# A change to a kernel

A Trainium2 kernel in raw Bass. Each change is traced through the code before it is run; then its result is given, and at the end why.

## The inputs

From the reference program:

~~~python
D_MODEL = 1024
BATCH = 1
SEQ = 512
DEPTH = 1
D_ATTN = 512
HEAD_DIM = 64
N_ATTN_HEADS = D_ATTN // HEAD_DIM
D_CONV = D_MODEL - D_ATTN
N_CONV_GROUPS = D_CONV // 64
CONV_WIDTH = 3
Q_BLOCK = 128
D_IN_PROJ = 3 * D_ATTN + 3 * D_CONV
N_GROUPS = 4
EXPERTS_PER_GROUP = 8
N_EXPERTS = N_GROUPS * EXPERTS_PER_GROUP
TOP_K_IN_GROUP = 2
D_EXPERT = 256
DEEPNORM_ALPHA = (2.0 * DEPTH) ** 0.25
DEEPNORM_BETA = (8.0 * DEPTH) ** -0.25
N_ADA = 6
LN_EPS = 1e-5
kernel_name = "hybrid_stickbreak_shortconv_hmoe_deepnorm_adaln"
_drawn_inputs = setup_inputs
def setup_inputs(seed: int = 0) -> dict:
    key = jax.random.key(seed)
    ks = jax.random.split(key, 20)
    f32 = jnp.float32
    d = D_MODEL
    x = jax.random.normal(ks[0], (BATCH, SEQ, d), f32)
    c = jax.random.normal(ks[1], (BATCH, d), f32)
    w_ada = jax.random.normal(ks[2], (DEPTH, d, N_ADA * d), f32) * (0.1 * d ** -0.5)
    ada_noise = 0.01 * jax.random.normal(ks[3], (DEPTH, N_ADA, d), f32)
    gate_bias = jnp.array([0.0, 0.0, 1.0, 0.0, 0.0, 1.0], f32)[None, :, None]
    b_ada = (ada_noise + gate_bias).reshape(DEPTH, N_ADA * d)
    w_in = jax.random.normal(ks[4], (DEPTH, d, D_IN_PROJ), f32) * d ** -0.5
    conv_w = jax.random.normal(ks[5], (DEPTH, CONV_WIDTH, D_CONV), f32) * CONV_WIDTH ** -0.5
    w_out = jax.random.normal(ks[6], (DEPTH, d, d), f32) * (d ** -0.5 * DEEPNORM_BETA)
    ln1_g = 1.0 + 0.01 * jax.random.normal(ks[7], (DEPTH, d), f32)
    ln1_b = 0.01 * jax.random.normal(ks[8], (DEPTH, d), f32)
    w_router_group = jax.random.normal(ks[9], (DEPTH, d, N_GROUPS), f32) * d ** -0.5
    b_router_group = 0.01 * jax.random.normal(ks[10], (DEPTH, N_GROUPS), f32)
    w_router_expert = jax.random.normal(ks[11], (DEPTH, d, N_EXPERTS), f32) * d ** -0.5
    b_router_expert = 0.01 * jax.random.normal(ks[12], (DEPTH, N_EXPERTS), f32)
    w_gate = jax.random.normal(ks[13], (DEPTH, N_EXPERTS, d, D_EXPERT), f32) * d ** -0.5
    w_up = jax.random.normal(ks[14], (DEPTH, N_EXPERTS, d, D_EXPERT), f32) * d ** -0.5
    w_down = jax.random.normal(ks[15], (DEPTH, N_EXPERTS, D_EXPERT, d), f32) \
        * (D_EXPERT ** -0.5 * DEEPNORM_BETA)
    ln2_g = 1.0 + 0.01 * jax.random.normal(ks[16], (DEPTH, d), f32)
    ln2_b = 0.01 * jax.random.normal(ks[17], (DEPTH, d), f32)
    return {"x": x, "c": c, "w_ada": w_ada, "b_ada": b_ada, "w_in": w_in,
            "conv_w": conv_w, "w_out": w_out, "ln1_g": ln1_g, "ln1_b": ln1_b,
            "w_router_group": w_router_group, "b_router_group": b_router_group,
            "w_router_expert": w_router_expert, "b_router_expert": b_router_expert,
            "w_gate": w_gate, "w_up": w_up, "w_down": w_down,
            "ln2_g": ln2_g, "ln2_b": ln2_b}
def setup_inputs(seed=0):
    import zlib
    import numpy as np
    out = dict(_drawn_inputs(seed))
    spreads = {}
    factors = {'ln1_g': 4.21,
     'ln1_b': 4.394,
     'b_router_group': 8.0,
     'b_router_expert': 7.73,
     'ln2_g': 5.714,
     'ln2_b': 5.744}
    for name, (base, spread) in spreads.items():
        noise = np.random.default_rng([zlib.crc32(name.encode()), seed]).standard_normal(out[name].shape)
        drawn = base * np.exp(spread * noise) if base else spread * noise
        out[name] = __import__('jax').numpy.asarray(drawn.astype(out[name].dtype))
    for name, factor in factors.items():
        out[name] = (out[name] * factor).astype(out[name].dtype)
    return out
~~~

## The kernel

This version passes the check below. Parts that the changes do not touch are left out, as marked.

~~~python
from contextlib import ExitStack
import concourse.bass as bass
from concourse import mybir
F32 = mybir.dt.float32
BF16 = mybir.dt.bfloat16
I32 = mybir.dt.int32
U32 = mybir.dt.uint32
ALU = mybir.AluOpType
ACT = mybir.ActivationFunctionType
AX = mybir.AxisListType.X
P = 128
D = 1024
T = 512
KC = D // P
TC = T // P
DA = 512
HD = 64
# ... lines 18 to 21 left out
NE = NG * EPG
# ... lines 23 to 29 left out
SLOTS = 64
HALF = NE // 2
NPAIR = NE // 2
NOVB = 16
NOVP = NOVB // 2
NCOL = NPAIR + NOVP
GU_RING, DN_RING, X_RING, Y_RING = 8, 6, 3, 2
# ... lines 37 to 54 left out
OVT = 256
# ... lines 56 to 59 left out
def layer_kernel(nc, x, c, w_ada, b_ada, w_in, conv_w, w_out, ln1_g, ln1_b, w_router_group,
# ... lines 61 to 63 left out
    with ctx:
        base = (nc.sbuf_base + 31) // 32 * 32
        def at(name, shape, off, dt=F32):
            return nc.alloc_sbuf_tensor_at(name, shape, dt, offset=base + off)
        def sem(name):
            return ctx.enter_context(nc.semaphore(name))
        KB = 1024
        EXP_B = 24 * KB
        PAIR1, PAIR2, REST = 48 * KB, 96 * KB, 144 * KB
# ... lines 73 to 101 left out
        rows = [at(f"rows_{n}", [P, D], REST + (16 + 4 * k) * KB) for k, n in enumerate(("gate1", "b2", "a2", "gate2"))]
        gate1r, b2r, a2r, gate2r = rows
        ysb = [at(f"ysb{n}", [P, D], REST + o * KB) for n, o in enumerate((20, 24))]
# ... lines 105 to 110 stand in the diff
        norm2 = at("norm2", [1, 2, D], 0)
        slot_id = at("slot_id", [P, TC, 2, P], EXP_B + 8 * KB)
# ... lines 113 to 120 stand in the diff
        def sm(name, shape, dt=F32):
            n = 1
            for s in shape[1:]:
                n *= s
            o = small[0]
            small[0] += (n * (2 if dt == BF16 else 4) + 31) // 32 * 32
            return at(name, shape, o, dt)
        ident = sm("ident", [P, P])
        ones = sm("ones", [P, P])
        before = sm("before", [P, P], BF16)
        ones_b = sm("ones_b", [P, P], BF16)
        iota = sm("iota", [P, P])
        silu_sb = [sm(f"silu_sb{n}", [P, P]) for n in range(2)]
        hid = [sm(f"hid{n}", [P, P]) for n in range(2)]
        slot_tok = sm("slot_tok", [P, NCOL], I32)
        slot_row = sm("slot_row", [P, NCOL], I32)
        flag = sm("flag", [P, 1], I32)
        blk_exp = sm("blk_exp", [P, NOVB], I32)
        wk = sm("wk", [P, 2, TC])
        mh = sm("mh", [P, 1])
        last_row = sm("last_row", [P, 1])
# ... lines 142 to 148 left out
        var_e = sm("var_e", [P, 2 * TC])
        rstd = sm("rstd", [P, 2 * TC])
        neg_mean = sm("neg_mean", [P, TC + 3])
# ... lines 152 to 157 stand in the diff
        hidT = [at("hidT0", [P, P], REST + 56 * KB + 512), at("hidT1", [P, P], REST + 56 * KB + 1024)]
        rt = [REST + 20 * KB]
        def rtm(name, shape, dt=F32):
            n = 1
            for s in shape[1:]:
                n *= s
            o = rt[0]
            rt[0] += n * (2 if dt == BF16 else 4)
            assert rt[0] <= REST + 28 * KB
            return at(name, shape, o, dt)
# ... lines 168 to 170 left out
        g_idx, e_idx = rtm("g_idx", [P, TC, 8], U32), rtm("e_idx", [P, TC, 8], U32)
        not_g = rtm("not_g", [P, TC, NG])
        t32 = rtm("t32", [P, TC, NE])
        oh = rtm("oh", [P, 2, TC, NE], BF16)
# ... lines 175 to 181 stand in the diff
        sc = rtm("sc", [P, 20, 2, TC])
        ps = ctx.enter_context(nc.psum_tensor("ps", [P, 8, 512], F32))
        flat = ps.rearrange("p b n -> p (b n)")
        h2_dram = nc.dram_tensor("h2_dram", [T, D], F32, kind="Internal").ap()
        x1_dram = nc.dram_tensor("x1_dram", [T, D], F32, kind="Internal").ap()
        y_dram = nc.dram_tensor("y_dram", [2 * T, D], F32, kind="Internal").ap()
# ... lines 188 to 196 left out
        ld_dn = [sem(f"ld_dn{n}") for n in range(DN_RING)]
# ... lines 198 to 204 stand in the diff
        scattered = [sem(f"scattered{n}") for n in range(Y_RING)]
# ... lines 206 to 222 left out
        mb_done, pos_done, hot_done, tab_done, slots_ready = (
            sem("mb_done"), sem("pos_done"), sem("hot_done"), sem("tab_done"), sem("slots_ready"))
# ... lines 225 to 228 left out
        xe_done, xe_ev, gu_done, silu_done, hid_done = (
            sem("xe_done"), sem("xe_ev"), sem("gu_done"), sem("silu_done"), sem("hid_done"))
# ... lines 231 to 237 stand in the diff
        def wait(eng, s, n):
# ... lines 239 to 265 left out
        def expert(n):
            return n // 2 + n % 2 * HALF
# ... lines 268 to 283 left out
        X1_BY_DVE = (3, 2)
        TURN = 256
        def x1_held(i):
            return flat[:, 4 * 512:6 * 512] if i == 3 else flat[:, 0:D]
        GATE_BANK = (2, 6)
        ROWS_AT = 2 * 512
        def down_bank(n):
            return 2 if n == NE - 1 else 7
        def h2T_of(i):
            return h2T[i == 2]
        TAIL = (2, 3, 1, 0)
        def sum_bank(i):
            return 2 * TAIL.index(i)
# ... lines 297 to 300 left out
        def _(sp):
# ... lines 302 to 330 left out
            for what in SEQ:
# ... lines 332 to 339 left out
                src = w_ada[0].rearrange("(p k) n -> p k n", k=KC) if kind == "ada" else \
# ... lines 341 to 388 left out
            sp.wait_ge(x1_last, 2 + 2 * len(X1_BY_DVE))
# ... lines 390 to 404 left out
            with sp.If(more > 0):
                with sp.Fori(0, NOVP) as j:
                    sp.wait_ge(dn_done, NE + 2 * j)
                    for e in range(2):
                        ex = sp.value_load(blk_exp[0:1, bass.ds(j + e * NOVP, 1)], min_val=0, max_val=NE - 1)
                        for g, w in enumerate((w_gate, w_up)):
                            sp.dma_start(w_gu[e][:, g], w[0, bass.ds(ex, 1)].rearrange("o (p k) f -> p (o k) f", k=KC)
                                         ).then_inc(ov_ld, 16)
# ... lines 413 to 427 stand in the diff
                sp.dma_start(out_rows[i], x1_back[:, i]).then_inc(st_out, 16)
            for n in range(2):
                cols = slice(n * 512, (n + 1) * 512)
                sp.wait_ge(fin_done[0], n + 1)
                sp.dma_start(out_rows[0][:, cols], x1_back[:, 0, cols]).then_inc(st_out, 16)
            sp.wait_ge(st_out, 16 * (TC + 1))
        @block.gpsimd
        def _(pool):
            g = nc.gpsimd
            g.memset(b24[:], 0.0).then_inc(fills, 1)
            g.memset(ident[:], 0.0).then_inc(fills, 1)
            g.memset(ones[:], 1.0).then_inc(fills, 1)
# ... lines 440 to 492 left out
            def x1_rows(i):
# ... lines 494 to 497 left out
                g.tensor_tensor(xs[:, i], xs[:, i], b1r[:], ALU.add).then_inc(x1_done, 1)
# ... lines 499 to 502 left out
            def scatter(j, buf, sem_done):
# ... lines 504 to 509 stand in the diff
                g.tensor_tensor(shift_n[:, n:n + 1], neg_mean[:, n:n + 1], rstd[:, n:n + 1], ALU.mult).then_inc(shift_done, 1)
# ... lines 511 to 523 left out
            pool.wait_ge(x1_last, 2 + len(X1_BY_DVE))
            g.memset(xg[1][:], 0.0).then_inc(xg_clear, 1)
# ... lines 526 to 531 stand in the diff
                if j + X_RING < NPAIR:
                    n = rows_buffer(j + X_RING)
                    pool.wait_ge(gu_done, 2 * j + 2)
# ... lines 535 to 538 left out
                if j == NPAIR - 3:
                    pool.wait_ge(gu_done, NE - 6)
                    g.iota(slot_id[:], [[2 * P, TC], [1, 2], [2, P]], base=0, channel_multiplier=0,
                           allow_small_or_imprecise_dtypes=True).then_inc(slot_ids, 1)
                pool.wait_ge(y_ev, 2 * j + 2)
# ... lines 544 to 546 left out
            with pool.If(more > 0):
                pool.wait_ge(xe_done, NPAIR)
# ... lines 549 to 556 stand in the diff
            inv_std(TC + 3)
            pool.wait_ge(n2_ev, 4)
            pool.wait_ge(divided, 1)
            g.tensor_tensor(x1_back[:, 2], x1_back[:, 2], g2r[:], ALU.mult).then_inc(pool_did, 1)
            inv_std(TC + 1)
            pool.wait_ge(pool_did, 2)
            g.tensor_tensor(x1_back[:, 2], x1_back[:, 2], bb2r[:], ALU.add).then_inc(fin_done[2], 1)
            inv_std(TC)
        @block.scalar
        def _(act):
# ... lines 567 to 570 left out
            act.dma_start(b_rows[0:2 * KC, :], b_ada[0][0:2 * D].rearrange("(r p) -> r p", p=P)).then_inc(ld_br1, 16)
# ... lines 572 to 575 left out
            for k in range(KC):
                act.wait_ge(xt_done, k + 1)
                s.copy(hT[:, k], ps[:, GRP, :]).then_inc(xt_ev, 1)
            for n in range(16):
                act.wait_ge(proj_done, n + 1)
                src = ps[:, n % 8]
                if n < 4:
                    s.mul(qT[:, n], src, HD ** -0.5).then_inc(proj_ev, 1)
# ... lines 584 to 667 left out
            act.wait_ge(x1_last, 2 + 2 * len(X1_BY_DVE))
            def xe_copy(j):
                act.wait_ge(xe_done, j + 1)
                s.copy(xT[turned_buffer(j)].rearrange("p k t -> p (k t)"), flat[:, ROWS_AT:ROWS_AT + D]).then_inc(xe_ev, 1)
            def hid_t(y, e):
# ... lines 673 to 675 left out
                s.copy(hidT[e][:], ps[:, GATE_BANK[e], TURN:TURN + P]).then_inc(tr_ev, 1)
            def silu(y, e):
                act.wait_ge(gu_done, y + 1)
                if not isinstance(y, int) or y >= 2:
                    act.wait_ge(hid_done, y - 1)
                s.activation(silu_sb[e][:], ps[:, GATE_BANK[e], 0:P], ACT.Silu).then_inc(silu_done, 1)
            def norm_rows():
                for n in range(4):
                    act.wait_ge(n2_done, n + 1)
                    s.copy((g2r, bb2r)[n // 2][:, n % 2 * 512:(n % 2 + 1) * 512], ps[:, (3, GATE_BANK[1])[n % 2]]).then_inc(n2_ev, 1)
            def pair(j):
                if j == NPAIR - 3:
                    act.wait_ge(gu_done, NE - 6)
# ... lines 689 to 692 left out
                silu(2 * j, 0)
# ... lines 694 to 699 stand in the diff
            x_first = xT[turned_buffer(0)]
            act.wait_ge(xe_half, 1)
            s.copy(x_first[:, 0:KC // 2].rearrange("p k t -> p (k t)"), ps[:, 2]).then_inc(xe_half_ev, 1)
            act.wait_ge(xe_done, 1)
            s.copy(x_first[:, KC // 2:].rearrange("p k t -> p (k t)"), ps[:, 3]).then_inc(xe_ev, 1)
# ... lines 705 to 709 left out
            with act.If(more > 0):
                with act.Fori(0, NOVP) as j:
                    act.wait_ge(xe_done, NPAIR + j + 1)
                    s.copy(xT[2].rearrange("p k t -> p (k t)"), flat[:, ROWS_AT:ROWS_AT + D]).then_inc(xe_ev, 1)
                    for e in range(2):
                        act.wait_ge(gu_done, NE + 2 * j + e + 1)
# ... lines 716 to 723 stand in the diff
            s.mul(neg_mean[:, TC + 2:TC + 3], tile_total[:, 0:1], -1.0 / D).then_inc(totals, 1)
            act.wait_ge(totals, 2)
            s.activation(x1_back[:, 2], flat[:, 0:D], ACT.Square, bias=neg_mean[:, TC + 2:TC + 3],
# ... lines 727 to 732 left out
        def _(dve):
            w = nc.vector
            count = [0]
            def did(ins):
                count[0] += 1
                ins.then_inc(dve_did, 1)
            def settle():
                dve.wait_ge(dve_did, count[0])
            def link(ins):
                did(ins)
                settle()
# ... lines 744 to 755 left out
            def ada_col_chunk(c):
# ... lines 757 to 759 left out
                for k in range(1, KC):
                    if k == KC // 2:
                        dve.wait_ge(ld_ada[c][1], 32)
                    ins = w.scalar_tensor_tensor(out=acc, in0=ada_in[c][:, k], scalar=csil[:, 3, k:k + 1], in1=acc,
# ... lines 764 to 883 left out
            def choose(first, n):
# ... lines 885 to 909 left out
                w.tensor_tensor(mb[:, tiles], oh[:, 0, tiles], oh[:, 1, tiles], ALU.add).then_inc(mb_done, 1)
# ... lines 911 to 915 left out
            dve.wait_ge(logit_done, TC)
            choose(TC - 1, 1)
            gsum, gprob = sc[:, 2, 1], sc[:, 1, 1]
            kc8 = lambda t: t.rearrange("p k c -> p (k c)")
            ot = oh_t.rearrange("p k c e -> p (k c e)")
            MO = T // SLOTS - 1
            def pick(dst, per_expert):
                link(w.tensor_tensor(oh_t[:], oh[:], per_expert, ALU.mult))
# ... lines 924 to 933 stand in the diff
            def slots_of(tab, first, n):
# ... lines 935 to 939 left out
            pos, blk0, over, rowv, beyond, q2, colo, tmp = (sc[:, n] for n in range(5, 13))
            high_part = lem.rearrange("p c e -> p (c e)")
            for part, vals in enumerate((lowv, highv)):
                did(w.tensor_tensor(colhot[:, :, part], oh.rearrange("p k c e -> p (k c) e"),
                                    kc8(vals[:]).unsqueeze(2).to_broadcast([P, 8, NE]), ALU.mult))
            dve.wait_ge(pos_done, 1)
            pick(pos, ps[:, 5, 0:TC * NE].rearrange("p (c e) -> p c e", c=TC).unsqueeze(1).to_broadcast([P, 2, TC, NE]))
            w.tensor_tensor(rowhot[:, :, 0:SLOTS], kc8(pos).unsqueeze(2).to_broadcast([P, 8, SLOTS]),
                            iota[:, 0:SLOTS].unsqueeze(1).to_broadcast([P, 8, SLOTS]), ALU.is_equal).then_inc(hot_done, 1)
            w.tensor_tensor(g4[:, 0], lg[:, :, 0:NG], g_top[:, :, 0:1].to_broadcast([P, TC, NG]), ALU.subtract
                            ).then_inc(gap_done, 1)
            w.tensor_tensor(sc[:, 1, 0], e_top[:, :, 1], e_top[:, :, 0], ALU.subtract).then_inc(gap_done, 1)
            dve.wait_ge(tab_done, 1)
            slots_of(ps[:, 4, 0:2 * NPAIR].rearrange("p (s n) -> p s n", s=2), 0, NPAIR).then_inc(slots_ready, 1)
# ... lines 954 to 961 left out
            for n, i in enumerate(X1_BY_DVE):
                dve.wait_ge(x1_last, 2 + n + 1)
                w.tensor_tensor(x1_held(i), xs[:, i], b1r[:], ALU.add).then_inc(x1_last, 1)
            dve.wait_ge(gap_exp, 1)
            link(w.tensor_reduce(gsum, g4[:, 1], AX, ALU.add))
            dve.wait_ge(gap_exp, 2)
# ... lines 968 to 973 stand in the diff
                                     iota[:, 1:MO + 1].unsqueeze(1).to_broadcast([P, n, MO]), least))
                link(w.tensor_reduce(dst, over_m, AX, ALU.add))
# ... lines 976 to 979 left out
            src, dst = 0, 1
            for d in (1, 2, 4, 8, 16):
                link(w.tensor_tensor(cum[dst][:, 16:], cum[src][:, 16:], cum[src][:, 16 - d:16 - d + NE], ALU.add))
                src, dst = dst, src
            incl = cum[src][:, 16:]
            first_blk = t32[:, 1]
            link(w.tensor_tensor(first_blk, incl, nov, ALU.subtract))
            pick(blk0, first_blk.unsqueeze(1).unsqueeze(1).to_broadcast([P, 2, TC, NE]))
            link(w.tensor_scalar(tmp, pos, 1.0 / SLOTS, None, ALU.mult))
            blocks_beyond(kc8(over), kc8(tmp), 8, ALU.is_ge)
            def overflow_hot():
                link(w.scalar_tensor_tensor(out=colo, in0=blk0, scalar=-1.0, in1=over, op0=ALU.add, op1=ALU.add))
                link(w.tensor_scalar(q2, colo, float(NOVP), None, ALU.is_ge))
# ... lines 993 to 995 left out
                link(w.tensor_scalar(beyond, pos, float(SLOTS), None, ALU.is_ge))
                link(w.tensor_scalar(tmp, beyond, -1.0, -float(NOWHERE), ALU.add, ALU.mult))
# ... lines 998 to 1003 stand in the diff
                    b3 = oh_t[:].rearrange("p k c e -> p (k c) e")
                    link(w.tensor_tensor(b3, incl.unsqueeze(1).to_broadcast([P, 8, NE]),
                                         iota[:, 8 * half:8 * half + 8].unsqueeze(2).to_broadcast([P, 8, NE]), ALU.is_le))
# ... lines 1007 to 1014 stand in the diff
            def hidden(y, e):
# ... lines 1016 to 1018 left out
                w.tensor_tensor(hid[e][:], ps[:, GATE_BANK[e], P:2 * P], silu_sb[e][:], ALU.mult).then_inc(hid_done, 1)
            def y_out(y, e):
                j, to = y // 2, ysb[y // 2 % Y_RING]
                dve.wait_ge(dn_done, y + 1)
# ... lines 1023 to 1031 stand in the diff
                    y_out(2 * j - 1, 1)
                    last_hot()
                hidden(2 * j, 0)
                if 0 < j < NPAIR - 1:
# ... lines 1036 to 1041 stand in the diff
                    overflow_experts()
# ... lines 1043 to 1055 stand in the diff
            for j in range(NPAIR - 2):
                if j == NPAIR - 3:
# ... lines 1058 to 1073 stand in the diff
                        w.tensor_tensor(hid[e][:], ps[:, GATE_BANK[e], P:2 * P], silu_sb[e][:], ALU.mult).then_inc(hid_done, 1)
                        dve.wait_ge(dn_done, NE + 2 * j + e + 1)
                        for b in range(2):
                            ins = w.tensor_tensor(ysb[0][e * HD:(e + 1) * HD, b * 512:(b + 1) * 512],
# ... lines 1078 to 1083 stand in the diff
                moments(TC + i)
            def centre(i, src):
                settle()
                w.scalar_tensor_tensor(out=x1_back[:, i], in0=src, scalar=mv[:, TC + i, 0:1], in1=g2r[:],
                                       op0=ALU.subtract, op1=ALU.mult).then_inc(centred, 1)
            def finish(i, cols):
# ... lines 1090 to 1121 stand in the diff
        @block.tensor
        def _(pe):
# ... lines 1124 to 1127 left out
            t.transpose(ps[:, GRP - 1, 0:n_cw], conv_rows[0:n_cw, :], ident[0:n_cw, 0:n_cw]).then_inc(cw_done, 1)
            pe.wait_ge(ld_br1, 16)
            t.transpose(ps[:, GRP - 1, P:P + 2 * KC], b_rows[0:2 * KC, :], ident[0:2 * KC, 0:2 * KC]).then_inc(cw_done, 1)
# ... lines 1131 to 1191 left out
            for wi in W_ORDER[:1]:
                st = landed(pe, ("w", wi))
                for f in range(CW // P):
                    dst = proj_bank()
# ... lines 1196 to 1198 left out
            for wi in W_ORDER[1:3]:
                st = landed(pe, ("w", wi))
                for i in range(TC):
                    dst = proj_bank()
# ... lines 1203 to 1297 left out
            transpose_h2(2)
# ... lines 1299 to 1305 stand in the diff
            pe.wait_ge(mb_done, 2)
# ... lines 1307 to 1319 left out
            ins.then_inc(tab_done, 1)
# ... lines 1321 to 1346 left out
            def turn(y, e):
# ... lines 1348 to 1350 left out
                t.transpose(ps[:, GATE_BANK[e], TURN:TURN + P], hid[e][:], ident[:]).then_inc(tr_done, 1)
# ... lines 1352 to 1356 left out
            def finish(n):
                pe.wait_ge(tr_ev, n + 1)
                pe.wait_ge(ld_dn[n % DN_RING], 16 * (n // DN_RING + 1))
# ... lines 1360 to 1371 stand in the diff
                for n in range(4):
# ... lines 1373 to 1375 left out
            def pair(j):
                if j > 0:
# ... lines 1378 to 1384 stand in the diff
                        finish(2 * j - 1)
                    if j == NPAIR - 3:
                        norm_rows()
                else:
# ... lines 1389 to 1394 stand in the diff
                if j + 1 < NPAIR:
# ... lines 1396 to 1399 left out
                if j == 0:
# ... lines 1401 to 1409 stand in the diff
            pe.wait_ge(gathered[0], 16)
# ... lines 1411 to 1415 left out
            pe.wait_ge(hot_ready, 1)
            pe.wait_ge(flag_ready, 1)
            more = pe.value_load(flag[0:1, 0:1], min_val=0, max_val=NOVB)
# ... lines 1419 to 1425 stand in the diff
                    for e in range(2):
                        gate_up(e, xT[2], w_gu[e], gu_done)
                        pe.wait_ge(hid_done, NE + 2 * j + e + 1)
# ... lines 1429 to 1462 stand in the diff
def kernel(**inputs):
# ... lines 1464 to 1479 left out
~~~

## The check

Each version is built for the chip and then run in the instruction-level simulator with its race detector on. The run must end, and the outputs must be finite and agree with the reference within bounds. A version can fail by a data race, a semaphore race, a deadlock, NaN or inf, wrong values, a read of memory that it has not written, or a refusal by the build. The simulator fills memory that was never written with NaN and refuses most reads of bytes that still belong to an earlier tile. The race detector takes semaphore waits and drains, with what follows from them, as order. Queue order serves between TensorE's matmuls and transposes, except in the row-tile case below; on another engine it does not order a compute instruction's write after an earlier compute instruction's read, whatever the distance. It also counts as data races, when nothing orders them, two engines on one PSUM bank and 32-partition quadrant, reads included; two matmuls from different row tiles of one tiling mode into one bank and quadrant; and two Pool instructions in which different Q7 cores both read or both write the same 16 partitions, the cores being counted from each operand's start partition. A wait on an engine's compute instruction covers its earlier compute instructions. Most reads of SBUF or PSUM bytes last written under another tensor's name are refused, padding included.

## Change 1, to the kernel above

~~~diff
--- before.py
+++ after.py
@@ -105,6 +105,7 @@
         mixT = at("mixT", [P, TC, KC, P], REST + 32 * KB)
         xg = [at(f"xg{n}", [P, D], REST + o * KB) for n, o in enumerate((16, 48, 52))]
         xT = [at(f"xT{n}", [P, KC, P], REST + o * KB) for n, o in enumerate((16, 48, 52))]
+        colhot_w = at("colhot_w", [P, 8, 3, NE], REST + 16 * KB, BF16)
         g1r = at("g1r", [P, D], REST + 48 * KB)
         b1r = at("b1r", [P, D], REST + 52 * KB)
         x1_back = at("x1_back", [P, TC, D], 0)
@@ -113,8 +114,6 @@
         ones_back = at("ones_back", [P, P], EXP_B + 12 * KB)
         hot_w = at("hot_w", [P, TC, 2, P], PAIR2)
         zeros = at("zeros", [P, D], PAIR2)
-        y_tok = [at(f"y_tok{i}", [P, 2, D], PAIR1 + (i + 1) * 8 * KB) for i in range(TC)]
-        diag = at("diag", [P, TC, 2, P], REST + 48 * KB)
         g2r = at("g2r", [P, D], PAIR1)
         bb2r = at("bb2r", [P, D], PAIR1 + 4 * KB)
         small = [REST + 56 * KB]
@@ -152,6 +151,10 @@
         shift_n = sm("shift_n", [P, TC + 3])
         w_r = sm("w_r", [P, KC, NR])
         b_r = sm("b_r", [P, NR])
+        w_part = sm("w_part", [P, 3, 2 * TC], BF16)
+        w_rest = sm("w_rest", [P, 2, 2 * TC])
+        slot_w = sm("slot_w", [P, NE])
+        ov_w = sm("ov_w", [P, NOVP])
         lowv = sm("lowv", [P, 2, TC])
         highv = sm("highv", [P, 2, TC])
         assert base + small[0] <= nc.sbuf_usable_end, (small[0], nc.sbuf_usable_end - base)
@@ -175,7 +178,7 @@
         rowhot = rtm("rowhot", [P, 8, P], BF16)
         oh_t = at("oh_t", [P, 2, TC, NE], rt[0] - 2 * 8 * P)
         colhot = rtm("colhot", [P, 8, 2, NE], BF16)
-        colhot_ov = rtm("colhot_ov", [P, 8, 3, NOVP], BF16)
+        colhot_ov = rtm("colhot_ov", [P, 8, 6, NOVP], BF16)
         mb = rtm("mb", [P, TC, NE], BF16)
         cum = [rtm(f"cum{n}", [P, 16 + NE]) for n in range(2)]
         g4 = rtm("g4", [P, 2, TC, NG])
@@ -198,7 +201,8 @@
         st_x1 = [sem(f"st_x1{i}") for i in range(TC)]
         zeros_ready, zeroed, x1_last = sem("zeros_ready"), sem("zeroed"), sem("x1_last")
         ld_x1 = [sem(f"ld_x1{i}") for i in range(TC)]
-        ld_y = [[sem(f"ld_y{i}{k}") for k in range(2)] for i in range(TC)]
+        added = [sem(f"added{i}") for i in range(TC)]
+        wk_ready, w_steps, w_hot, slot_w_ready = sem("wk_ready"), sem("w_steps"), sem("w_hot"), sem("slot_w_ready")
         st_h2 = [sem(f"st_h2{n}") for n in range(2)]
         gathered = [sem(f"gathered{n}") for n in range(X_RING)]
         ov_gathered, xg_clear = sem("ov_gathered"), sem("xg_clear")
@@ -231,7 +235,7 @@
         tr_done, tr_ev, dn_done, y_ev = sem("tr_done"), sem("tr_ev"), sem("dn_done"), sem("y_ev")
         xe_half, xe_half_ev = sem("xe_half"), sem("xe_half_ev")
         diag_done, summed = sem("diag_done"), sem("summed")
-        slot_ids, w_rows, hot_ready, partial = sem("slot_ids"), sem("w_rows"), sem("hot_ready"), sem("partial")
+        slot_ids, hot_ready, multiplied, joined = sem("slot_ids"), sem("hot_ready"), sem("multiplied"), sem("joined")
         n2_done, n2_ev = sem("n2_done"), sem("n2_ev")
         totals = sem("totals")
         centred, divided, fin_done = sem("centred"), sem("divided"), [sem(f"fin_done{i}") for i in range(TC)]
@@ -413,15 +417,9 @@
                         sp.dma_start(w_dn[e][:], w_down[0, bass.ds(ex, 1)].rearrange("o (a p) n -> p (o a) n", p=P)
                                      ).then_inc(ov_ld, 16)
                 sp.wait_ge(scattered[0], 16 * (NPAIR // Y_RING + NOVP))
-            for n in range(Y_RING):
-                sp.wait_ge(scattered[n], 16 * ((NPAIR - n) // Y_RING))
             sp.wait_ge(n2_done, 4)
-            for i in TAIL:
-                if i not in X1_BY_DVE:
-                    sp.dma_start(x1_back[:, i], x1_dram.rearrange("(i p) n -> i p n", p=P)[i]).then_inc(ld_x1[i], 16)
-                for k in range(2):
-                    sp.dma_start(y_tok[i][:, k], y_dram.rearrange("(i p k) n -> i k p n", p=P, k=2)[i, k]
-                                 ).then_inc(ld_y[i][k], 16)
+            for i in (1, 0):
+                sp.dma_start(x1_back[:, i], x1_dram.rearrange("(i p) n -> i p n", p=P)[i]).then_inc(ld_x1[i], 16)
             out_rows = out[0].rearrange("(i p) n -> i p n", p=P)
             for i in (3, 2, 1):
                 sp.wait_ge(fin_done[i], 1)
@@ -504,6 +502,27 @@
                 g.indirect_dma_start(out=y_dram, out_offset=bass.IndirectOffsetOnAxis(ap=slot_row[:, j:j + 1], axis=0),
                                      in_=buf[:], in_offset=None,
                                      bounds_check=2 * T - 1, oob_is_err=False).then_inc(sem_done, 16)
+            def slot_weights():
+                flat_w = wk.rearrange("p k c -> p (k c)")
+                pool.wait_ge(wk_ready, 1)
+                src = flat_w
+                for part in range(3):
+                    g.tensor_copy(w_part[:, part], src).then_inc(w_steps, 1)
+                    pool.wait_ge(w_steps, 2 * part + 1)
+                    if part < 2:
+                        g.tensor_tensor(w_rest[:, part], src, w_part[:, part], ALU.subtract).then_inc(w_steps, 1)
+                        pool.wait_ge(w_steps, 2 * part + 2)
+                        src = w_rest[:, part]
+                for part in range(3):
+                    g.tensor_tensor(colhot_w[:, :, part], oh.rearrange("p k c e -> p (k c) e"),
+                                    w_part[:, part].unsqueeze(2).to_broadcast([P, 8, NE]), ALU.mult).then_inc(w_hot, 1)
+            def add_rows(i, k):
+                if k == 0:
+                    pool.wait_ge(ld_x1[i], 16)
+                else:
+                    pool.wait_ge(added[i], 16)
+                g.dma_start(out=x1_back[:, i], in_=y_dram.rearrange("(i p k) n -> i k p n", p=P, k=2)[i, k],
+                            accum_op=ALU.add).then_inc(added[i], 16)
             def inv_std_shift(n):
                 inv_std(n)
                 pool.wait_ge(rstd_done, norm_at(n) + 1)
@@ -526,6 +545,8 @@
             pool.wait_ge(xg_clear, 2)
             gather(1, xg[1], gathered[1])
             pool.wait_ge(xe_done, 1)
+            slot_weights()
+            pool.wait_ge(tab_done, 2)
             gather(2, xg[rows_buffer(2)], gathered[rows_buffer(2)])
             pool.wait_ge(zeroed, 16 * 4)
             for j in range(NPAIR - 1):
@@ -549,8 +570,14 @@
                 for j in range(NOVP):
                     pool.wait_ge(xe_done, NPAIR + j)
                     gather(NPAIR + j, xg[0], ov_gathered)
-                    pool.wait_ge(y_ev, NE + 2 * j + 2)
+                    pool.wait_ge(y_ev, NE + 3 * j + 3)
                     scatter(NPAIR + j, ysb[0], scattered[0])
+                pool.wait_ge(scattered[0], 16 * (NPAIR // Y_RING + NOVP))
+            for n in range(Y_RING):
+                pool.wait_ge(scattered[n], 16 * ((NPAIR - n) // Y_RING))
+            pool.wait_ge(ld_dn[(NE - 1) % DN_RING], 16 * ((NE - 1) // DN_RING + 1))
+            for i, k in ((2, 0), (3, 0), (1, 0), (2, 1), (3, 1), (0, 0), (1, 1), (0, 1)):
+                add_rows(i, k)
             pool.wait_ge(totals, 3)
             g.tensor_scalar(var_e[:, TC + 2:TC + 3], tile_total[:, 1:2], 1.0 / D, EPS, ALU.mult, ALU.add).then_inc(totals, 1)
             inv_std_shift(TC + 2)
@@ -694,6 +721,9 @@
                 if j == NPAIR - 3:
                     norm_rows()
                 hid_t(2 * j, 0)
+                if j == NPAIR - 1:
+                    for i in (2, 3):
+                        s.copy(x1_back[:, i], x1_held(i)).then_inc(ld_x1[i], 16)
                 silu(2 * j + 1, 1)
                 if j + 1 < NPAIR:
                     xe_copy(j + 1)
@@ -716,8 +746,6 @@
                         s.activation(silu_sb[e][:], ps[:, GATE_BANK[e], 0:P], ACT.Silu).then_inc(silu_done, 1)
                         act.wait_ge(tr_done, NE + 2 * j + e + 1)
                         s.copy(hidT[e][:], ps[:, GATE_BANK[e], TURN:TURN + P]).then_inc(tr_ev, 1)
-            for i in (2, 3):
-                s.copy(x1_back[:, i], x1_held(i)).then_inc(ld_x1[i], 16)
             act.wait_ge(summed, 2)
             s.activation(x1_back[:, 2], flat[:, 0:D], ACT.Identity, accum_out=tile_total[:, 0:1]).then_inc(totals, 1)
             act.wait_ge(totals, 1)
@@ -924,10 +952,10 @@
                 link(w.tensor_reduce(dst, oh_t[:], AX, ALU.add))
             def column_hot(hot, col, n):
                 colb = kc8(col).unsqueeze(2).to_broadcast([P, 8, n])
-                link(w.tensor_tensor(hot[:, :, 2], colb, iota[:, 0:n].unsqueeze(1).to_broadcast([P, 8, n]), ALU.is_equal))
-                for part, vals in enumerate((lowv, highv)):
-                    did(w.tensor_tensor(hot[:, :, part], hot[:, :, 2], kc8(vals[:]).unsqueeze(2).to_broadcast([P, 8, n]),
-                                        ALU.mult))
+                link(w.tensor_tensor(hot[:, :, 5], colb, iota[:, 0:n].unsqueeze(1).to_broadcast([P, 8, n]), ALU.is_equal))
+                dve.wait_ge(w_steps, 5)
+                for part, vals in enumerate((kc8(lowv[:]), kc8(highv[:]), w_part[:, 0], w_part[:, 1], w_part[:, 2])):
+                    did(w.tensor_tensor(hot[:, :, part], hot[:, :, 5], vals.unsqueeze(2).to_broadcast([P, 8, n]), ALU.mult))
             def row_hot(row):
                 return w.tensor_tensor(rowhot[:], kc8(row).unsqueeze(2).to_broadcast([P, 8, P]),
                                        iota[:].unsqueeze(1).to_broadcast([P, 8, P]), ALU.is_equal)
@@ -968,6 +996,7 @@
             link(w.scalar_tensor_tensor(out=gprob, in0=sc[:, 2, 0], scalar=1.0, in1=gsum, op0=ALU.add, op1=ALU.mult))
             link(w.reciprocal(wk[:, 0], gprob))
             link(w.tensor_tensor(wk[:, 1], wk[:, 0], sc[:, 2, 0], ALU.mult))
+            w.engine_nop().then_inc(wk_ready, 1)
             def blocks_beyond(dst, count, n, least):
                 over_m = ot[:, 0:n * MO].rearrange("p (e m) -> p e m", m=MO)
                 link(w.tensor_tensor(over_m, count.unsqueeze(2).to_broadcast([P, n, MO]),
@@ -998,6 +1027,7 @@
                 link(w.tensor_tensor(rowv, rowv, tmp, ALU.add))
                 column_hot(colhot_ov, colo, NOVP)
                 settle()
+                dve.wait_ge(tab_done, 2)
                 row_hot(rowv).then_inc(hot_done, 1)
             def overflow_experts():
                 for half in range(2):
@@ -1007,8 +1037,13 @@
                     link(w.tensor_reduce(sc[:, 15 + half].rearrange("p k c -> p (k c)"), b3, AX, ALU.add))
                 link(w.tensor_scalar(blk_exp[:], sc[:, 15:17].rearrange("p n k c -> p (n k c)"), float(NE - 1), None, ALU.min))
                 w.engine_nop().then_inc(flag_ready, 1)
+            def sum_parts(dst, parts, n):
+                link(w.tensor_copy(dst, parts[:, 0:n]))
+                link(w.tensor_tensor(dst, dst, parts[:, n:2 * n], ALU.add))
+                link(w.tensor_tensor(dst, dst, parts[:, 2 * n:3 * n], ALU.add))
             def overflow_slots():
-                dve.wait_ge(tab_done, 2)
+                dve.wait_ge(tab_done, 3)
+                sum_parts(ov_w[:], ps[:, GATE_BANK[1], OVT + 2 * NOVP:OVT + 5 * NOVP], NOVP)
                 link(slots_of(ps[:, GATE_BANK[1], OVT:OVT + 2 * NOVP].rearrange("p (s n) -> p s n", s=2), NPAIR, NOVP))
                 w.tensor_copy(flag[:], incl[:, NE - 1:NE]).then_inc(flag_ready, 1)
                 dve.wait_ge(flag_ready, 1)
@@ -1023,9 +1058,11 @@
                 if e == 0:
                     wait(dve, scattered[j % Y_RING], 16 * (j // Y_RING))
                 for b in range(2):
-                    ins = w.tensor_tensor(to[e * HD:(e + 1) * HD, b * 512:(b + 1) * 512],
-                                          ps[b * HD:(b + 1) * HD, down_bank(y), :],
-                                          gate2r[b * HD:(b + 1) * HD, b * 512:(b + 1) * 512], ALU.mult)
+                    ins = w.scalar_tensor_tensor(out=to[e * HD:(e + 1) * HD, b * 512:(b + 1) * 512],
+                                                 in0=ps[b * HD:(b + 1) * HD, down_bank(y), :],
+                                                 scalar=slot_w[b * HD:(b + 1) * HD, expert(y):expert(y) + 1],
+                                                 in1=gate2r[b * HD:(b + 1) * HD, b * 512:(b + 1) * 512],
+                                                 op0=ALU.mult, op1=ALU.mult)
                 ins.then_inc(y_ev, 1)
             def pair(j):
                 if j == NPAIR - 1:
@@ -1036,6 +1073,8 @@
                     y_out(2 * j - 1, 1)
                 if j == 0:
                     overflow_hot()
+                    sum_parts(slot_w[:], ps[:, down_bank(0), 0:3 * NE], NE)
+                    w.engine_nop().then_inc(slot_w_ready, 1)
                 hidden(2 * j + 1, 1)
                 if j == 0:
                     overflow_slots()
@@ -1043,13 +1082,10 @@
                 y_out(2 * j, 0)
             def last_hot():
                 dve.wait_ge(slot_ids, 1)
-                dve.wait_ge(w_rows, 1)
+                dve.wait_ge(gu_done, NE - 3)
                 link(w.tensor_copy(last_row[:], slot_row[:, NPAIR - 1:NPAIR]))
-                for b in range(2):
-                    some = slice(b * TC // 2, (b + 1) * TC // 2)
-                    did(w.scalar_tensor_tensor(out=hot_w[:, some].rearrange("p c k t -> p (c k t)"),
-                                               in0=slot_id[:, some].rearrange("p c k t -> p (c k t)"), scalar=last_row[:, 0:1],
-                                               in1=ps[:, (3, GATE_BANK[1])[b]], op0=ALU.is_equal, op1=ALU.mult))
+                did(w.tensor_scalar(hot_w.rearrange("p c k t -> p (c k t)"), slot_id.rearrange("p c k t -> p (c k t)"),
+                                    last_row[:, 0:1], None, ALU.is_equal))
                 settle()
                 w.tensor_tensor(hot_w[:, :, 0], hot_w[:, :, 0], hot_w[:, :, 1], ALU.add).then_inc(hot_ready, 1)
             dve.wait_ge(row_summed, 8)
@@ -1058,16 +1094,12 @@
                     dve.wait_ge(gu_done, NE - 6)
                     w.memset(ones_back[:], 1.0).then_inc(diag_done, 1)
                 pair(j)
-            dve.wait_ge(gu_done, 2 * (NPAIR - 2))
-            for i in range(TC):
-                for k in range(2):
-                    w.tensor_scalar(diag[:, i, k], ident[:], wk[:, k, i:i + 1], None, ALU.mult).then_inc(diag_done, 1)
             pair(NPAIR - 2)
             pair(NPAIR - 1)
             y_out(NE - 1, 1)
             more = dve.value_load(flag[0:1, 0:1], min_val=0, max_val=NOVB)
             with dve.If(more > 0):
-                with dve.Fori(0, NOVP) as j:
+                for j in range(NOVP):
                     dve.wait_ge(scattered[0], 16 * (NPAIR // Y_RING) + 16 * j)
                     for e in range(2):
                         dve.wait_ge(silu_done, NE + 2 * j + e + 1)
@@ -1078,6 +1110,8 @@
                                                   ps[b * HD:(b + 1) * HD, (7, 2)[e], :],
                                                   gate2r[b * HD:(b + 1) * HD, b * 512:(b + 1) * 512], ALU.mult)
                         ins.then_inc(y_ev, 1)
+                    dve.wait_ge(y_ev, NE + 3 * j + 2)
+                    w.tensor_scalar(ysb[0][:], ysb[0][:], ov_w[:, j:j + 1], None, ALU.mult).then_inc(y_ev, 1)
             def statistics(i, src):
                 for n in range(2):
                     did(w.bn_stats(bn[:, i, n], src[:, n * 512:(n + 1) * 512]))
@@ -1090,32 +1124,27 @@
                 dve.wait_ge(rstd_done, norm_at(TC + i) + 1)
                 w.scalar_tensor_tensor(out=x1_back[:, i, cols], in0=x1_back[:, i, cols], scalar=rstd[:, TC + i:TC + i + 1],
                                        in1=bb2r[:, cols], op0=ALU.mult, op1=ALU.add).then_inc(fin_done[i], 1)
-            def tile_sum(i):
-                dve.wait_ge(summed, sum_bank(i) + 2)
-                return flat[:, sum_bank(i) * 512:(sum_bank(i) + 2) * 512]
-            def first_terms(i, n):
-                dve.wait_ge(ld_x1[i], 16)
-                for k in range(n):
-                    dve.wait_ge(ld_y[i][k], 16)
-                    ins = w.scalar_tensor_tensor(out=x1_back[:, i], in0=y_tok[i][:, k], scalar=wk[:, k, i:i + 1],
-                                                 in1=x1_back[:, i], op0=ALU.mult, op1=ALU.add)
-                    if k + 1 < n:
-                        link(ins)
-                ins.then_inc(partial, 1)
-            for i in TAIL[:3]:
-                first_terms(i, 2)
-            first_terms(0, 1)
-            statistics(3, tile_sum(3))
+            def join(i):
+                dve.wait_ge(added[i], 32)
+                dve.wait_ge(multiplied, TAIL.index(i) + 1)
+                w.tensor_tensor(x1_back[:, i], flat[:, sum_bank(i) * 512:(sum_bank(i) + 2) * 512], x1_back[:, i], ALU.add
+                                ).then_inc(joined, 1)
+                dve.wait_ge(joined, TAIL.index(i))
+            first_sum = flat[:, sum_bank(0) * 512:(sum_bank(0) + 2) * 512]
+            join(3)
+            statistics(3, x1_back[:, 3])
             dve.wait_ge(n2_ev, 4)
-            centre(3, tile_sum(3))
-            statistics(1, tile_sum(1))
+            centre(3, x1_back[:, 3])
+            join(1)
+            statistics(1, x1_back[:, 1])
             dve.wait_ge(centred, 1)
             finish(3, slice(0, D))
-            centre(1, tile_sum(1))
-            statistics(0, tile_sum(0))
+            centre(1, x1_back[:, 1])
+            dve.wait_ge(summed, 4)
+            statistics(0, first_sum)
             dve.wait_ge(centred, 2)
             finish(1, slice(0, D))
-            centre(0, tile_sum(0))
+            centre(0, first_sum)
             dve.wait_ge(centred, 3)
             finish(0, slice(0, 512))
             finish(0, slice(512, D))
@@ -1299,7 +1328,7 @@
             route(1)
             pe.wait_ge(row_summed, 7)
             pe.wait_ge(mixg_done, 2 * TC - 1)
-            t.matmul(ps[:, 6], ones[:], gate2r[:, 0:512], start=True, stop=True)
+            t.matmul(ps[:, 6, 0:256], ones[:], gate2r[:, 0:256], start=True, stop=True)
             route(2)
             transpose_h2(3, halves=2)
             route(3, halves=2)
@@ -1360,12 +1389,13 @@
                 if n >= 1:
                     pe.wait_ge(y_ev, n if down_bank(n) == down_bank(n - 1) else n - 1)
                 down(n % 2, w_dn[n % DN_RING], dn_done, down_bank(n))
-            def weight_rows():
-                pe.wait_ge(diag_done, 2 * TC + 1)
-                for i in range(TC):
-                    for k in range(2):
-                        ins = t.matmul(ps[:, (3, GATE_BANK[1])[i // 2], (2 * (i % 2) + k) * P:(2 * (i % 2) + k + 1) * P], ones_back[:], diag[:, i, k], start=True, stop=True)
-                ins.then_inc(w_rows, 1)
+            def slot_weights():
+                pe.wait_ge(w_hot, 3)
+                for c in range(8):
+                    for b in range(2):
+                        ins = t.matmul(ps[b * SLOTS:(b + 1) * SLOTS, down_bank(0), 0:3 * NE], rowhot[:, c, 0:SLOTS],
+                                       colhot_w[:, c].rearrange("p w e -> p (w e)"), start=c == 0, stop=c == 7)
+                ins.then_inc(tab_done, 1)
             def norm_rows():
                 pe.wait_ge(diag_done, 1)
                 pe.wait_ge(ld_n2, 32)
@@ -1378,7 +1408,6 @@
                     turn(2 * j - 1, 1)
                     if j == NPAIR - 1:
                         finish(2 * j - 1)
-                        weight_rows()
                     pe.wait_ge(xe_ev, j + 1)
                     gates(2 * j)
                     if j < NPAIR - 1:
@@ -1389,6 +1418,8 @@
                     pe.wait_ge(xe_half_ev, 1)
                     gates(0, xe_ev)
                 turn(2 * j, 0)
+                if j == 0:
+                    slot_weights()
                 if j == NPAIR - 3:
                     pe.wait_ge(n2_ev, 4)
                 gates(2 * j + 1)
@@ -1401,9 +1432,11 @@
                     pe.wait_ge(hot_done, 2)
                     pe.wait_ge(hid_done, 2)
                     for c in range(8):
-                        ins = t.matmul(ps[:, GATE_BANK[1], OVT:OVT + 2 * NOVP], rowhot[:, c],
-                                       colhot_ov[:, c, 0:2].rearrange("p s n -> p (s n)"), start=c == 0, stop=c == 7)
+                        ins = t.matmul(ps[:, GATE_BANK[1], OVT:OVT + 5 * NOVP], rowhot[:, c],
+                                       colhot_ov[:, c, 0:5].rearrange("p s n -> p (s n)"), start=c == 0, stop=c == 7)
                     ins.then_inc(tab_done, 1)
+                if j == 0:
+                    pe.wait_ge(slot_w_ready, 1)
                 finish(2 * j)
                 if j == 0:
                     pe.wait_ge(flag_ready, 1)
@@ -1419,7 +1452,7 @@
             with pe.If(more > 0):
                 with pe.Fori(0, NOVP) as j:
                     pe.wait_ge(ov_gathered, 16 * (j + 1))
-                    pe.wait_ge(y_ev, NE + 2 * j)
+                    pe.wait_ge(y_ev, NE + 3 * j)
                     expert_rows(0, xe_done)
                     pe.wait_ge(xe_ev, NPAIR + j + 1)
                     pe.wait_ge(ov_ld, 96 * (j + 1))
@@ -1429,34 +1462,26 @@
                         t.transpose(ps[:, GATE_BANK[e], TURN:TURN + P], hid[e][:], ident[:]).then_inc(tr_done, 1)
                         pe.wait_ge(tr_ev, NE + 2 * j + e + 1)
                         down(e, w_dn[e], dn_done, (7, 2)[e])
-                pe.wait_ge(y_ev, NE + 2 * NOVP)
-            def last_rows(i):
+                pe.wait_ge(y_ev, NE + 3 * NOVP)
+            def last_rows(i, alone):
                 for n in range(2):
-                    t.matmul(ps[:, sum_bank(i) + n], hot_w[:, i, 0], ysb[(NPAIR - 1) % Y_RING][:, n * 512:(n + 1) * 512],
-                             start=True, stop=False)
-            def other_terms(i, by_pe):
-                pe.wait_ge(partial, TAIL.index(i) + 1)
+                    ins = t.matmul(ps[:, sum_bank(i) + n], hot_w[:, i, 0], ysb[(NPAIR - 1) % Y_RING][:, n * 512:(n + 1) * 512],
+                                   start=True, stop=alone)
+                ins.then_inc(multiplied, 1)
+            def other_terms(i):
+                pe.wait_ge(added[i], 32)
                 for n in range(2):
-                    ins = t.matmul(ps[:, sum_bank(i) + n], ident[:], x1_back[:, i, n * 512:(n + 1) * 512],
-                                   start=False, stop=not by_pe)
-                    if not by_pe:
-                        ins.then_inc(summed, 1)
-                if by_pe:
-                    pe.wait_ge(ld_y[i][1], 16)
-                    for n in range(2):
-                        t.matmul(ps[:, sum_bank(i) + n], diag[:, i, 1], y_tok[i][:, 1, n * 512:(n + 1) * 512],
-                                 start=False, stop=True).then_inc(summed, 1)
+                    t.matmul(ps[:, sum_bank(i) + n], ident[:], x1_back[:, i, n * 512:(n + 1) * 512],
+                             start=False, stop=True).then_inc(summed, 1)
             pe.wait_ge(y_ev, NE)
             pe.wait_ge(ld_x1[2], 16)
-            last_rows(2)
-            last_rows(3)
-            other_terms(2, False)
             pe.wait_ge(ld_x1[3], 16)
-            last_rows(1)
-            other_terms(3, False)
-            last_rows(0)
-            other_terms(1, False)
-            other_terms(0, True)
+            last_rows(2, False)
+            last_rows(3, True)
+            other_terms(2)
+            last_rows(1, True)
+            last_rows(0, False)
+            other_terms(0)
 _INS = ["x", "c", "w_ada", "b_ada", "w_in", "conv_w", "w_out", "ln1_g", "ln1_b", "w_router_group",
         "b_router_group", "w_router_expert", "b_router_expert", "w_gate", "w_up", "w_down", "ln2_g", "ln2_b"]
 _OUTS = [((1, T, D), "float32")]
~~~

### Trace

1. Diff in order.
- New `colhot_w` (bf16, REST+16 KB, 1536 bytes); `y_tok` and `diag` go.
- New small tensors `w_part`, `w_rest`, `slot_w`, `ov_w`.
- `colhot_ov` grows from 3 to 6 parts.
- Semaphores: `added`, `wk_ready`, `w_steps`, `w_hot`, `slot_w_ready`, `multiplied`, `joined` come; `ld_y`, `w_rows`, `partial` go.
- SP loads only `x1_back` rows 1 and 0 and drops the `scattered` waits.
- Pool gains `slot_weights()` and accumulating `add_rows`; the overflow scatter waits on `y_ev` by threes.
- ACT copies the held x1 tiles inside pair 15.
- DVE: `column_hot` makes five products, `wk_ready` is raised, `sum_parts` is added, `y_out` scales by `slot_w`, `last_hot` becomes 0/1, and the overflow loop is unrolled and scales by `ov_w`.
- DVE tail: `join` replaces `first_terms`.
- PE: narrower filler matmul, `slot_weights()` into `down_bank(0)`, a five-part overflow table, new tail sums.

2. Space. `colhot_ov` takes 8·6·8·2 = 768 bytes instead of 384, inside the region asserted to end by `REST + 28 * KB`. Lines 168 to 170 hold other `rtm` tensors and are left out, so that total cannot be formed. The small region grows by 48 + 64 + 128 + 32 = 272 bytes; its total cannot be formed either. No finding.

3. Pool `slot_weights` semaphores. `w_steps` goes copy 1, subtract 2, copy 3, subtract 4, copy 5; the waits ask 1, 2, 3, 4, 5. DVE asks 5 before it reads `w_part`. `w_hot` reaches 3 and PE waits for 3. All operands are in SBUF, so Pool may read them. `wk` is complete because `link` settles before the `engine_nop` that raises `wk_ready`.

4. Can the new chain deadlock? DVE raises `wk_ready` before any pair. Pool waits `xe_done` 1 and then that. PE runs `turn(0, 0)`, which needs the first `hidden`, then waits `w_hot` 3. DVE `overflow_hot` comes after `hidden(0, 0)` and waits `tab_done` 2, which PE raises at the end of its `slot_weights`. The order is acyclic on the printed lines.

5. Weight layout. `expert(y)` picks the column in `slot_w`. The table is written to partitions 0–63 and 64–127 alike, so the scalar slice `b*HD:(b+1)*HD` meets the same slot in both halves. The three bf16 parts are summed by `sum_parts` over columns 0–31, 32–63 and 64–95. The two halves lie in different quadrants of bank 7, so each `start` clears only its own quadrants, as the Trainium skill's PSUM page states. The layout is consistent.

6. What does PE read in `slot_weights`? The stationary operand is `rowhot[:, c, 0:SLOTS]` for c = 0 to 7. It was written before `hot_done` by `w.tensor_tensor(rowhot[:, :, 0:SLOTS], ...)`. Are those bytes still that tensor's when PE arrives in pair 0?

The declarations are `rowhot = rtm("rowhot", [P, 8, P], BF16)`, then `oh_t = at("oh_t", [P, 2, TC, NE], rt[0] - 2 * 8 * P)`. `rowhot` takes 8·128·2 = 2048 bytes and `rt[0]` has moved past it, so `oh_t` begins exactly at the start of `rowhot`. `oh_t` is fp32: 2·4·32·4 = 1024 bytes. It covers `rowhot` rows c = 0, 1, 2, 3 (256 bytes each).

7. Is `oh_t` written between? `pick` begins `link(w.tensor_tensor(oh_t[:], oh[:], per_expert, ALU.mult))`. `pick(pos, ...)` runs before `rowhot` is filled, which is harmless. After `wk_ready`, straight-line DVE code runs `pick(blk0, first_blk...)`, and then `blocks_beyond(kc8(over), ...)`, which writes `over_m` in `ot`, a view of the same bytes. All this comes before `pair(0)`. The next printed fill of `rowhot` is `row_hot(rowv)` in `overflow_hot`, and that now waits `dve.wait_ge(tab_done, 2)`, after PE's new read.

Before the change, the only reader of the first `rowhot` contents had finished by `tab_done` 1, which DVE awaits before `slots_of` and so before `pick(blk0)`. The change adds a later reader of overwritten bytes.

8. Is the overlap certain, or a matter of timing? `pick(blk0)` is linked, so DVE waits for it. DVE then issues `hidden(0, 0)`, whose `hid_done` feeds `turn(0, 0)`; PE's `slot_weights` follows that in the code. The write therefore always precedes the read, ordered by semaphores, so it is not a race. At c = 0, `rowhot[:, 0, 0:64]` covers bytes 0–127 of the region, last written under the name `oh_t`. The check refuses such a read. Had it been allowed, the bits of fp32 products would have been taken as bf16 selectors and the slot weights would be wrong. The omitted lines 976–979 and 993–995 might hold something else, but every printed line agrees.

9. Remaining places. `oh`, which Pool reads, lies in the bytes that `ysb` later covers; `y_out(0)` follows `overflow_hot`, whose `tab_done` 2 wait follows `w_hot` 3. `scattered` counts are 8 and 7 scatters, matching `(NPAIR - n) // Y_RING`. `add_rows` for k = 1 waits `added[i]` at 16, so the two accumulates into one tile do not overlap, which the Trainium skill's DMA page demands.

10. Tail. `last_rows(2)` writes banks 0–1 after `ld_x1[2]`; `last_rows(1)` writes banks 4–5 after `ld_x1[3]`, so the held tiles are copied out first. `join` reads one PSUM operand and waits `multiplied` at 1 for tile 3, where `TAIL.index(3)` is 1, so it needs 2, and PE raises 2 after tile 3. For tile 1 the need is 3. `joined` is 1 after tile 3 and 2 after tile 1, matching the indices. In the overflow loop `y_ev` rises three times per trip, and PE, Pool and DVE count by three.

11. Weighing. The certain fault is PE's first read of `rowhot` in its `slot_weights`: rows 0 to 3 belong by then to `oh_t`, on every schedule and for every input. It comes in pair 0, before any tail code. The forecast is a refused read of bytes holding another tensor's data.

Verdict before the run: it reads memory that it has not written, or goes out of bounds (chance of passing: 5 in 100).

### Result

The version read memory that it had not written, or went out of bounds.

~~~text
RuntimeError: Attempt to read data for sbuf tensor rowhot_182 (id: 139) accessed memory that's potentially conflicting with
  - oh_t_183 (line 67, 
~~~

## Trying a fix

Steps 6 to 8 found this. `rowhot_182` (id 139) is the tensor read; `oh_t_183` is the conflicting one, and line 67 is the allocation inside `at`. The message is cut there. The repair must rewrite the slot selectors after the last `oh_t` write and make PE wait.

~~~diff
--- before.py
+++ after.py
@@ -1026,4 +1026,6 @@
                 link(w.tensor_scalar(tmp, beyond, -1.0, -float(NOWHERE), ALU.add, ALU.mult))
                 link(w.tensor_tensor(rowv, rowv, tmp, ALU.add))
+                w.tensor_tensor(rowhot[:, :, 0:SLOTS], kc8(pos).unsqueeze(2).to_broadcast([P, 8, SLOTS]),
+                                iota[:, 0:SLOTS].unsqueeze(1).to_broadcast([P, 8, SLOTS]), ALU.is_equal).then_inc(hot_done, 1)
                 column_hot(colhot_ov, colo, NOVP)
                 settle()
@@ -1392,4 +1394,5 @@
             def slot_weights():
                 pe.wait_ge(w_hot, 3)
+                pe.wait_ge(hot_done, 2)
                 for c in range(8):
                     for b in range(2):
@@ -1430,5 +1433,5 @@
                     expert_rows(j + 1, xe_done)
                 if j == 0:
-                    pe.wait_ge(hot_done, 2)
+                    pe.wait_ge(hot_done, 3)
                     pe.wait_ge(hid_done, 2)
                     for c in range(8):
~~~

The refill restores all eight selector rows under `rowhot`, and `hot_done` 2 orders PE's reads after it. `tab_done` 2 then orders the wide `row_hot` after those reads, with `hot_done` 3 for the overflow table. After `hidden(0, 0)`, DVE needs only Pool's `w_steps` before this, so no cycle appears. No space is added. The remaining risk is a hidden fault: the left-out buffer choices under `colhot_w`, earlier users of bank 7, or the tail, none of which has run yet. Chance of passing: 77 in 100.

The patched version passed the check.

The pass confirms that the refill cures the fault; the patched version was not run on a chip. It costs one DVE instruction and the freedom of PE's `slot_weights` to start before `overflow_hot`. "must rewrite": a separate scratch buffer for `oh_t` would also do, if there is room for it, which the printed lines do not show. "needs only Pool's `w_steps` before this": that wait follows the refill. "none of which has run yet": the `colhot_w` writes had, by `w_hot` 3.

## Why change 1 failed

The deciding rule is the check's, shown by the message: most reads of bytes last written under another tensor's name are refused, this one among them, however well semaphores order the write and the read. Before the change the first selectors seem to have been used up by `tab_done` 1, though those matmul lines are left out, and the next printed use followed a fresh `row_hot`. A chip would be harmed too: the bits of fp32 values would serve as bf16 selectors and give wrong slot weights (not run).

The trace in hindsight. Steps 6 to 8 decided it: the address of `oh_t`, the later `pick(blk0, ...)` and PE's new read in pair 0. The message does not name the instruction; among the printed reads of `rowhot` the PE matmul in `slot_weights` is the only one that follows the `oh_t` write without a fresh fill. Step 8's doubt about left-out lines 976–979 and 993–995 is settled as far as the conflict goes.

Step 7 has one loose claim: "the only reader of the first `rowhot` contents had finished by `tab_done` 1" rests partly on left-out PE lines; the printed `ins.then_inc(tab_done, 1)` and the DVE's wait support it. Step 2's 272 bytes is wrong: `sm` rounds each tensor up to 32 bytes, so `w_part` takes 64 and the growth is 288. Step 1 says that SP drops the `scattered` waits, but the one inside its `If` stays. Step 10's "waits `multiplied` at 1 for tile 3" is a slip: the wait asks for 2, as the same sentence then says.

The failing run never reached the tail of step 10. The patched version ran to the end and passed, and it keeps those tail lines as the change wrote them. Step 8's "fp32 products" is not exact for row 0: `blocks_beyond(kc8(over), ...)` writes 8·7 fp32 comparison results, 224 bytes, over the products there, so its selectors would be the bits of those results.

To carry over. When a change adds a later reader of a buffer that another tensor overlays by address, list every write to the overlay between the buffer's fill and the new read, including writes through views such as `ot`.
